# A change to a kernel

A Trainium2 kernel in raw Bass. Each change is traced through the code before it is run; then its result is given, and at the end why.

## The inputs

From the reference program:

~~~python
D_MODEL = 1024
BATCH = 1
SEQ = 256
DEPTH = 2
N_A_LAYERS = DEPTH // 2
N_B_LAYERS = DEPTH - N_A_LAYERS
CHUNK = 128
GMLP_WIDTH = 2 * D_MODEL
GMLP_GROUPS = 16
GMLP_GROUP_DIM = GMLP_WIDTH // GMLP_GROUPS
N_HEADS = 16
HEAD_DIM = D_MODEL // N_HEADS
Q_BLOCK = 128
FFN_HIDDEN = -(-8 * D_MODEL // (3 * 256)) * 256
EPS = 1e-6
CHUNK_2 = 64
HEAD_DIM_2 = 64
ROPE_THETA = 10000.0
D_FF = 2816
DSA_Q_BLOCK = 32
A_HEADS = D_MODEL // (4 * HEAD_DIM_2)
A_VDIM = 2 * HEAD_DIM_2
B_HEADS = D_MODEL // (2 * HEAD_DIM_2)
IDX_HEADS = 8
IDX_DIM = 32
TOPK_MAX = 256
C_HEADS = D_MODEL // HEAD_DIM_2
C_LEFT_CHUNKS = 8
MAX_REL = 256
REL_TABLE = MAX_REL + CHUNK_2
MIX_WIDTH = A_HEADS * A_VDIM + B_HEADS * HEAD_DIM_2
EVEN_SIZES = (2 * A_HEADS * HEAD_DIM_2, 2 * A_HEADS * HEAD_DIM_2, A_HEADS * A_VDIM,
              B_HEADS * HEAD_DIM_2, B_HEADS * HEAD_DIM_2, B_HEADS * HEAD_DIM_2,
              IDX_HEADS * IDX_DIM, IDX_DIM, IDX_HEADS)
EVEN_PROJ = sum(EVEN_SIZES)
def setup_inputs(seed=0):
    out = dict(first_inputs(seed))
    for name, value in second_inputs(seed + 1).items():
        if name != "x":
            out[name + "_2"] = value
    return out
def setup_inputs(seed=0):
    import zlib
    import numpy as np
    out = dict(_drawn_inputs(seed))
    spreads = {}
    factors = {'a_b_in': 5.176,
     'a_ln_g': 4.747,
     'a_ln_b': 52.954,
     'kv_ada_b': 2.995,
     'k_norm_g': 4.038,
     'b_q_norm_g': 3.518,
     'even_subln_2': 60.931,
     'odd_rel_bias_2': 5.204,
     'norm_g_2': 2.816}
    for name, (base, spread) in spreads.items():
        noise = np.random.default_rng([zlib.crc32(name.encode()), seed]).standard_normal(out[name].shape)
        drawn = base * np.exp(spread * noise) if base else spread * noise
        out[name] = __import__('jax').numpy.asarray(drawn.astype(out[name].dtype))
    for name, factor in factors.items():
        out[name] = (out[name] * factor).astype(out[name].dtype)
    return out
~~~

## The kernel

This version passes the check below. Parts that the changes do not touch are left out, as marked.

~~~python
from contextlib import ExitStack
import numpy as np
import concourse.bass as bass
from concourse import mybir
F32 = mybir.dt.float32
F32R = mybir.dt.float32r
ALU = mybir.AluOpType
ACT = mybir.ActivationFunctionType
AX_X = mybir.AxisListType.X
D = 1024
T = 256
F = 2816
# ... lines 13 to 17 left out
NRAW, NW = 7, 4
# ... lines 19 to 22 left out
    def add(name, src, lead, kt, groups, first=0):
        out.append((name, kt, [[(src, lead, g)] if isinstance(g, list) else g for g in groups], first))
# ... lines 25 to 71 left out
    out, at = [], 0
# ... lines 73 to 77 left out
def stream():
    main = []
    for name, kt, groups, first in projections():
        for gi, parts in enumerate(groups, first):
            parts = list(parts)
            for k0, k in k_pieces(kt) if width(parts) > 128 else [(0, kt)]:
                main.append(("mm", parts, k0, k, width(parts), (name, gi)))
    def piece(src, lead, c, at):
        return ("ada", [(src, lead, cols(256 * c, 256))], 0, 8, 256, at + c)
    ada = [piece("ada_w", (0,), c, 0) for c in range(24)]
    ada += [piece("kv_ada_w", (), c, 48) for c in range(8)]
# ... lines 89 to 95 stand in the diff
        for (a0, b0), (a1, b1) in zip(marks, marks[1:]):
            if a0 <= i < a1 and given < b0 + -(-(i + 1 - a0) * (b1 - b0) // (a1 - a0)):
                items.append(ada.pop(0))
                given += 1
    assert not ada
    items.append(("rows", [("x", (0,), cols(0, 1024))], 0, 2, 1024, "x"))
    items += [("rows", [("norm_g_2", (l,), cols(0, 1024))], 0, 1, 48, ("gains", l)) for l in range(2)]
    out, off = [], 0
    for kind, parts, k0, k, n, tag in items:
        out.append((kind, off, parts, k0, k, n, tag))
        off += 128 * k * n
# ... lines 107 to 120 left out
def constants():
# ... lines 122 to 128 left out
    def rope(d):
        inv = np.float32(10000.0) ** (-np.arange(0, d, 2, dtype=np.float32) / np.float32(d))
        ang = np.arange(T, dtype=np.float32)[None, :] * inv.astype(np.float32)[:, None]
        rows = p % (d // 2)
# ... lines 133 to 149 left out
NORMS = {"a_out": dict(hv=1, early=True, halve=False), "dn0": dict(hv=2, early=True, halve=False),
# ... lines 151 to 159 left out
        self.sem, self.n, self.at = sem, 0, {}
# ... lines 161 to 171 left out
    def wait_ge(self, signal, key):
        v = signal.value(key, self.counting)
        if v > self.seen.get(id(signal), 0):
            self.seen[id(signal)] = v
            self.e.wait_ge(signal.sem, v)
    def then_inc(self, ins, signal, key):
        signal.n += 1
        signal.at[key] = signal.n
        ins.then_inc(signal.sem, 1)
class Ring:
    def __init__(self, bufs):
        self.bufs, self.turn, self.place, self.ends, self.before = bufs, 0, {}, {}, {}
# ... lines 184 to 187 left out
        before = self.before[key] = self.ends.get(i)
        self.ends[i] = end
        return self.bufs[i], before
    def of(self, key):
        return self.bufs[self.place.get(key, 0)]
# ... lines 193 to 196 left out
def build(nc, c_d, w_d, col_d, cst_d, x_d, row_d, bs_d, ws_d, rel_d, out_d):
    ctx = ExitStack()
    with ctx:
# ... lines 200 to 207 left out
        at = [0]
# ... lines 209 to 224 left out
        hh = sb("hh", [128, 8, T], F32R)
# ... lines 226 to 253 left out
        xs = place("xs", [128, 2, D], F32, side)
        junk = [place(f"junk{i}", [128, 512], F32, side + 8192 + 2048 * i) for i in range(2)]
        out_t = place("out_t", [128, 8, T], F32, side)
        hf = place("hf", [128, 8, 128], F32, side + 12288)
# ... lines 258 to 306 left out
        PRE = {"a_out": ("pre_ffn_g", 0, 4, 3), "dn0": ("kv_norm_g", 0, 13, 12), "q": ("pre_mix_g", 1, 7, 6),
               "o": ("pre_ffn_g", 1, 10, 9)}
        DER = {key: n for n, key in enumerate(["first", "a_out", "dn0", "q", "o"] + [("row", n) for n in ("a_out", "dn0", "o", "dn1")])}
        def inputs_of(name):
            if name in PRE:
                return der[:, DER[name], :], modcols(PRE[name][3])
            return pcols("norm_g", PLAIN[name]), None
        PLAIN = {"dn1": 0, "dn2": 2, "even_out": 4, "dn3": 6, "dn4": 8, "odd_out": 10}
        STAT, OVER = {"y": 0, "x": 4}, {"y": 8, "x": 9}
        RY, RX = OVER["y"], OVER["x"]
        def sums(name, m, o):
            return ss[:, list(NORMS).index(name), m, o:o + 1]
# ... lines 319 to 335 left out
        pairs = Ring([Pair(0), Pair(1), Pair(2)])
        fillp = Ring([Pair(0)])
        misc = Ring([bank[6], bank[7]])
# ... lines 339 to 345 left out
        of_group = {}
# ... lines 347 to 353 left out
        s_wh, s_wl, s_ada = signal("weight_hi"), signal("weight_lo"), signal("ada_taken")
        s_mm, s_stat, s_aux = signal("weights_multiplied"), signal("squares_summed"), signal("side_matmuls")
        s_sc, s_tr, s_pv = signal("scores"), signal("turned"), signal("values")
        s_hi, s_lo = signal("x_hi"), signal("x_lo")
        s_cact, s_sq, s_root, s_bias = signal("cact"), signal("squares"), signal("root"), signal("half_sums")
        s_gate, s_sideact = signal("gate"), signal("side_act")
        s_exp, s_pt = signal("exp"), signal("turned_copied")
        s_rs, s_mod, s_x, s_y = signal("rs"), signal("mod"), signal("x_new"), signal("y_scaled")
# ... lines 362 to 364 left out
        for name, gi in of_group:
# ... lines 366 to 428 left out
                    pass
            later.clear()
        FOX_NEEDS = [(16, 0, "second"), (16, 5, "own")]
        EVEN_NEEDS = [(8, 0, "b")]
        ODD_NEEDS = [(16, 0, "second"), (16, 5, "own")]
        def fox_rate(i):
            return i % 5 < 4
        def even_rate(i):
            return 3 if i < 9 else 1
        def odd_rate(i):
            return 1
# ... lines 440 to 446 stand in the diff
        def tensor_program(e):
            q = Queue(e)
            def mm(out, lhsT, rhs, start, stop):
                return e.matmul(out, lhsT, rhs, start=start, stop=stop, skip_group_check=True)
            def weights(j):
                kind, off, parts, k0, kt, n, tag = items[pieces[j]]
                w_h = wh[j % NW][:, 0:kt * n].rearrange("p (k n) -> p k n", k=kt)
                w_l = low[pieces[j] % NRAW][:, 0:kt * n].rearrange("p (k n) -> p k n", k=kt)
                return w_h, w_l, k0, kt, n
            def group(name, gi, src, end, ring=pairs, between=None):
                js = of_group[(name, gi)]
                pair, before = ring.begin((name, gi), end)
                hi, lo, key = src
                for j in js:
                    if between and j == js[1]:
                        between()
                    w_h, w_l, k0, kt, n = weights(j)
# ... lines 464 to 467 left out
                    def ready(s, k):
                        for half in range(2):
                            q.wait_ge(s, key(k0 + k, half))
                    if before and j == js[0]:
                        q.wait_ge(*before)
                    q.wait_ge(s_wh, j)
                    if j == js[-1]:
                        for m in range(nm):
                            for k in range(kt):
# ... lines 477 to 480 left out
                                q.wait_ge(s_wl, j)
                                ins = product(m, k, w_l, hi, False, k == kt - 1)
                            if m == nm - 1:
                                q.then_inc(ins, s_mm, (name, gi, "end"))
                                s_mm.at["piece", j] = s_mm.n
                            yield
                    else:
                        for k in range(kt):
# ... lines 489 to 491 left out
                            q.wait_ge(s_wl, j)
# ... lines 493 to 497 left out
                            if k == kt - 1:
                                q.then_inc(ins, s_mm, ("piece", j))
                            yield
            def row_products(name, gi, j, k, m, src, ring):
                js = of_group[(name, gi)]
                hi, lo, key = src
                w_h, w_l, k0, kt, n = weights(j)
                out = ring.of((name, gi)).rows[:, m, 0:n]
                at = k0 + k
                cols_ = slice(128 * m, 128 * m + 128)
                q.wait_ge(s_wh, j)
                q.wait_ge(s_hi, key(at, m))
                mm(out, hi[:, at, cols_], w_h[:, k, :], j == js[0] and k == 0, False)
                q.wait_ge(s_wl, j)
                mm(out, hi[:, at, cols_], w_l[:, k, :], False, False)
                q.wait_ge(s_lo, key(at, m))
                last = j == js[-1] and k == kt - 1
                ins = mm(out, lo[:, at, cols_], w_h[:, k, :], False, last)
                if last:
                    q.then_inc(ins, s_mm, (name, gi, m))
                    if m == 1:
# ... lines 519 to 524 stand in the diff
                    q.wait_ge(*before)
            def row_group(name, gi, src, end, ring=pairs, between=None, upto=None):
                js = of_group[(name, gi)]
                row_begin(name, gi, end, ring)
                for j in js[:upto]:
                    if between and j == js[1]:
                        between()
                    kt = items[pieces[j]][4]
                    if j == js[-1]:
                        for m in range(2):
                            for k in range(kt):
                                row_products(name, gi, j, k, m, src, ring)
                            yield
                    else:
                        for k in range(kt):
# ... lines 540 to 547 left out
            def rows(*args, **kw):
                run(row_group(*args, **kw))
            def tile_by_tile(name, gi, js, src, at=()):
                at = dict(at)
                n = 0
                for m in range(2):
                    for j in js:
                        for k in range(items[pieces[j]][4]):
                            for work in at.pop(n, ()):
                                work()
                            row_products(name, gi, j, k, m, src, pairs)
                            n += 1
                for step in sorted(at):
                    for work in at[step]:
                        work()
            def h(v):
                return hh, hl, lambda k, m: ("h", v, k, m)
            def hid(v):
                return hidh, hidl, lambda k, m: ("hid", v, k // 4, m)
            def stats(name):
                b, before = misc.begin(("stat", name), (s_root, name))
                q.wait_ge(s_set, "ones")
                for i in range(8):
                    q.wait_ge(s_sq, (name, i))
                    sq = ta.of(("sq", name, i // 4))[:, i % 4, :]
                    q.then_inc(mm(b[:, 0:T], ones, sq, i == 0, i == 7), s_stat, (name, i))
            def turn_h(hv, m, c, src, ready):
# ... lines 575 to 581 left out
                q.then_inc(ins, s_aux, ("hT", hv, m, c))
            def turning(name, m, c):
                def work():
                    o = NORMS[name]
                    if o["early"]:
                        turn_h(o["hv"], m, c, xs, (s_x, ("xs", name, m, c)))
                    else:
                        turn_h(o["hv"] or 14, m, c, x, (s_x, (name, m, c)))
                return work
            def tail(name, src):
                js = of_group[(name, 1)][-2:]
                n = sum(items[pieces[j]][4] for j in js)
                first, then = (2 * n, 2 * n + 1) if NORMS[name]["early"] else (n + 5, n + 6)
                tile_by_tile(name, 1, js, src, {first: [turning(name, 0, 0)], then: [turning(name, 0, 1)]})
# ... lines 596 to 603 stand in the diff
                tail(name, src)
            def gain_row(name):
                for c in range(2):
                    b, before = misc.begin(("row", name, c), (s_sideact, ("row", name, c)))
                    if before:
                        q.wait_ge(*before)
                    q.wait_ge(s_side, ("diagonal", name))
                    dg = tb.of(("row", name))[:, :, :].rearrange("p a (b t) -> p (a b) t", b=2)
                    for i in range(4):
                        ins = mm(b[:, 128 * i:128 * i + 128], ones, dg[:, 4 * c + i, :], i == 0, True)
                    q.then_inc(ins, s_aux, ("row", name, c))
            def rs_row(name):
                b, before = misc.begin(("rs", name), (s_side, ("rs", name)))
# ... lines 617 to 621 left out
                q.then_inc(ins, s_aux, ("rs", name))
            def turn_hid(f, i):
                s = tb.of(("hid", f, i))[:, :, :].rearrange("p (a b) t -> p a (b t)", a=2)
                for m in range(2):
# ... lines 626 to 631 left out
                    q.then_inc(ins, s_aux, ("hidT", f, i, m))
# ... lines 633 to 649 left out
            def small_tiles(key, ring, lhsT, rhs, of, end):
                for n in range(2):
# ... lines 652 to 659 left out
                    q.then_inc(ins, s_aux, (key, n))
# ... lines 661 to 723 left out
            def even_fill():
# ... lines 725 to 733 left out
                for n in range(2):
# ... lines 735 to 739 left out
                    q.then_inc(ins, s_aux, ("oa", n))
# ... lines 741 to 846 left out
            for qb in (1, 0):
                nk = 128 * (qb + 1)
                for jj in (0, 1):
                    used = [pairs.begin(("ix", qb, jj, n), (s_sideact, ("rl", qb, 4 * jj + 2 * n + 1))) for n in range(2)]
                    for j in range(4):
# ... lines 852 to 855 left out
                        q.then_inc(ins, s_aux, ("ix", qb, 4 * jj + j))
# ... lines 857 to 890 left out
        class Ahead:
# ... lines 892 to 924 left out
            def steps(self, name, gi, mode):
                js = of_group[(name, gi)]
                for j in js:
                    self.upto(j)
                    kt, n = items[pieces[j]][4:6]
# ... lines 930 to 934 left out
        def scalar_program(e):
            q = Queue(e)
            def make(i, part, parts):
# ... lines 938 to 943 left out
                if j >= NW:
                    q.wait_ge(s_mm, ("piece", j - NW))
                q.then_inc(e.activation(wh[j % NW][:, c], raw[i % NRAW][:, c], ACT.Copy), s_wh, (j, part))
# ... lines 947 to 956 left out
            def first_root():
# ... lines 958 to 960 left out
                q.then_inc(e.activation(root[:, :], b[:, 0:T], ACT.Sqrt, bias=eps[:, 0:1], scale=1.0 / D), s_root, "x0")
            def first_h(tiles):
                for m in tiles:
                    s = tb.of(("h", 0, m - m % 2))
                    q.wait_ge(s_y, ("h", 0, m))
                    q.then_inc(e.activation(hh[:, m, :], s[:, m % 4, :], ACT.Identity, bias=modcols(0)[:, m:m + 1]), s_hi, ("h", 0, m, 1))
                    s_hi.at["h", 0, m, 0] = s_hi.n
            def half_square(key, src, m, half):
                name, which = key
                o = STAT[which] + half
                q.then_inc(e.activation(junk[half][:, :], src, ACT.Square, accum_out=sums(name, m, o)), s_sq, (*key, m, half))
            def half_bias(key, m):
                name, which = key
                halved = which == "y" and NORMS[name]["halve"]
                q.wait_ge(s_set, "eps")
                q.wait_ge(s_sq, (*key, m, 0))
                o = STAT[which]
                q.then_inc(e.activation(sums(name, m, o + 2), sums(name, m, o), ACT.Identity, bias=(eps4 if halved else eps)[:, 0:1],
                                        scale=(4.0 if halved else 1.0) / D), s_bias, (*key, m))
            def root_of(key, m):
                name, which = key
                halved = which == "y" and NORMS[name]["halve"]
                o = STAT[which]
                q.wait_ge(s_bias, (*key, m))
                q.wait_ge(s_sq, (*key, m, 1))
                q.then_inc(e.activation(sums(name, m, o + 3), sums(name, m, o + 1), ACT.Sqrt, bias=sums(name, m, o + 2),
                                        scale=(4.0 if halved else 1.0) / D), s_root, (*key, m))
            def y_square(name, g, m):
                q.wait_ge(s_mm, (name, g, m))
                half_square((name, "y"), bank_of(name, g, m), m, g)
            def y_first(name):
                for m in range(2):
                    y_square(name, 0, m)
                    half_bias((name, "y"), m)
            def hi_of(hv, m, c):
                if hv == 3:
                    q.wait_ge(s_mm, (H_FREE[3], 1, m))
                    src = h3[:, m, 4 * c:4 * c + 4, :]
                else:
                    src = hf[:, 4 * c:4 * c + 4, :]
                q.wait_ge(*hf_done(hv, m, c))
# ... lines 1002 to 1034 stand in the diff
                        q.wait_ge(s_aux, ("hT", 14, m, 1))
                        q.then_inc(e.activation(out_t[:, 4:8, 128 * m:128 * m + 128],
                                                misc.of(("hT", 14, m, 1))[:, :].rearrange("p (c t) -> p c t", c=4), ACT.Copy),
                                   s_sideact, ("out", m))
            def gain_row(name, before):
                for c in range(2):
                    q.wait_ge(s_aux, ("row", name, c))
                    if before:
                        q.wait_ge(s_y, (before, 1, 1))
                    q.then_inc(e.activation(gain[:, 512 * c:512 * c + 512], misc.of(("row", name, c))[:, :], ACT.Copy),
                               s_sideact, ("row", name, c))
            def hid_hi(hv, i):
                nt = 4 if i < 5 else 2
                for m in range(2):
                    q.wait_ge(s_aux, ("hidT", hv - 1, i, m))
                    b = misc.of(("hidT", hv - 1, i, m))[:, 0:128 * nt].rearrange("p (c t) -> p c t", c=nt)
                    q.then_inc(e.activation(hidh[:, 4 * i:4 * i + nt, 128 * m:128 * m + 128], b, ACT.Copy), s_hi, ("hid", hv, i, m))
# ... lines 1052 to 1056 left out
            def ffn(f, name, before=None):
                t, dn = str(f), "dn" + str(f)
                scaled = not NORMS[name]["early"]
                for i in range(6):
# ... lines 1061 to 1071 left out
                    for m in range(2):
                        q.wait_ge(s_mm, (*gate, m))
                        kw = {}
                        if scaled:
                            q.wait_ge(s_rs, (name, "x", m))
                            kw = dict(scale=sums(name, m, RX))
                        q.then_inc(e.activation(a[:, m, 0:128 * nt], pairs.of(gate).rows[:, m, 0:128 * nt], ACT.Silu, **kw),
# ... lines 1079 to 1083 left out
            def head_squares(key, ring=pairs):
# ... lines 1085 to 1087 left out
                q.wait_ge(s_mm, (name, gi, "end"))
# ... lines 1089 to 1091 left out
            def head_roots(key, ring=misc, scale=1.0 / 64):
# ... lines 1093 to 1095 left out
                for n in range(2):
                    q.wait_ge(s_aux, (key, n))
                    b = ring.of((key, n)).rearrange("p (m t) -> p m t", m=2)
                    q.then_inc(e.activation(s[:, 2 * n:2 * n + 2, :], b, ACT.Ln, bias=eps[:, 0:1], scale=scale), s_root, (key, n))
                q.wait_ge(s_root, (key, 1))
                q.then_inc(e.activation(s[:, :, :], s[:, :, :], ACT.Exp, scale=-0.5), s_sideact, ("hn", key))
            def rope_copy(name, gi, end, ring=pairs):
# ... lines 1103 to 1105 left out
                q.wait_ge(s_mm, (name, gi, "end"))
                q.then_inc(e.activation(ta.of((key,))[:, :, :], ring.of((name, gi)).tiles, ACT.Copy), s_sq, (key,))
            def scaled_rows(key, dst, name, gi, rc, ring=pairs):
                for n in range(2):
                    q.wait_ge(s_mm, (name, gi, n))
                    q.wait_ge(s_rs, (rc, "x", n))
                    q.then_inc(e.activation(dst[:, n, :], ring.of((name, gi)).rows[:, n, :], ACT.Copy, scale=sums(rc, n, RX)),
                               s_sideact, ("v", key, n))
            def gate_sigmoid(g, ring):
                q.wait_ge(s_mm, (("gate", "gate1")[g], 0, "end"))
                q.then_inc(e.activation(gT[:, 4 * g:4 * g + 4, :], ring.of((("gate", "gate1")[g], 0)).tiles, ACT.Sigmoid),
                           s_gate, ("gate", g))
            def attention(kind, us, fill, rate, needs, split):
                later = []
                def exps(u):
                    for s in range(len(u["subs"])):
# ... lines 1122 to 1127 left out
                        q.then_inc(e.activation(pb[:, 0:nk], Sb.of(key)[:, 0:nk], ACT.Exp, scale=-1.0, bias=st[:, k, 0:1],
# ... lines 1129 to 1142 left out
            def tile_hi(hv, tile, src, ready):
                q.wait_ge(s_mm, last_mm(H_FREE[hv]))
                q.wait_ge(*ready)
                q.then_inc(e.activation(hh[:, tile, :], src, ACT.Copy), s_hi, ("h", hv, tile, 1))
# ... lines 1147 to 1158 left out
            def waiting(kind, hv, src):
# ... lines 1160 to 1232 left out
            def gelu_u(g):
# ... lines 1234 to 1238 left out
                for m in range(4):
                    ins = e.activation(a[:, m, :], pairs.of(("a_u", g)).tiles[:, m, :], ACT.Gelu_apprx_tanh,
                                       bias=colat("a_b_u", 4 * g + m))
# ... lines 1242 to 1254 left out
            def values(key, name, gi, dst):
                for m in range(2):
                    q.wait_ge(s_mm, (name, gi, m))
                    q.then_inc(e.activation(dst[:, m, :], pairs.of((name, gi)).rows[:, m, :], ACT.Copy), s_sideact, (key, m))
# ... lines 1259 to 1265 left out
            q.then_inc(e.activation(lf[1][:, :], lf[1][:, :], ACT.Exp, scale=-1.0), s_sideact, "lf_exp")
            q.wait_ge(s_sideact, "lf_exp")
            q.then_inc(e.activation(lf[1][:, :], lf[1][:, :], ACT.Ln, bias=1.0), s_sideact, "lf_ln")
# ... lines 1269 to 1286 left out
            q.wait_ge(s_aux, "lam")
            q.then_inc(e.activation(el, misc.of("lam")[:, 0:2], ACT.Exp), s_sideact, "lam")
# ... lines 1289 to 1302 left out
            for qb in (1, 0):
                nk = 128 * (qb + 1)
                for j in range(8):
# ... lines 1306 to 1308 left out
                    q.wait_ge(s_aux, ("ix", qb, j))
                    p = pairs.of(("ix", qb, j // 4, j % 4 // 2))
                    q.then_inc(e.activation(s[:, 0:nk], p.rows[:, j % 2, 0:nk], ACT.Relu), s_sideact, ("rl", qb, j))
# ... lines 1312 to 1336 left out
        def vector_program(e):
# ... lines 1338 to 1342 left out
            def make(i, part, parts):
# ... lines 1344 to 1361 left out
                q.wait_ge(s_wh, (j, part))
                q.then_inc(tt(low[i % NRAW][:, c], r[:, c], wh[j % NW][:, c], ALU.subtract), s_wl, (j, part))
                s_wl.at[j] = s_wl.n
            ahead = Ahead(make)
            def scaled(key, gains, sec, add_one):
                q.wait_ge(s_mod, ("sec", sec))
                q.wait_ge(s_ld["col"], 0)
                q.then_inc(stt(der[:, DER[key], :], modcols(sec), 1.0 if add_one else 0.0, gains, ALU.add, ALU.mult),
                           s_side, ("der", key))
            def first_h_of(j, acols, ready):
                q.wait_ge(s_rs, "x0")
# ... lines 1373 to 1376 left out
                for m in (2 * j, 2 * j + 1):
                    o = s[:, m % 4, :]
                    q.then_inc(stt(o, xT[:, m, :], acols[:, m:m + 1], rsx[:, :], ALU.mult, ALU.mult), s_y, ("h", 0, m))
                for m in (2 * j, 2 * j + 1):
                    q.wait_ge(s_hi, ("h", 0, m, 1))
                    q.then_inc(stt(hl[:, m, :], s[:, m % 4, :], modcols(0)[:, m:m + 1], hh[:, m, :], ALU.add, ALU.subtract),
                               s_lo, ("h", 0, m, 1))
                    s_lo.at["h", 0, m, 0] = s_lo.n
            def y_gain(name, g, m):
                key = ("yg", name, m)
                if g == 0:
                    _, before = tb.begin(key, (s_x, (name, m, 1)))
                    if before:
                        q.wait_ge(*before)
                if "row" in NORMS[name]:
                    q.wait_ge(s_gain, name)
                else:
                    q.wait_ge(s_sideact, ("row", name, 1))
                q.wait_ge(s_sq, (name, "y", m, g))
                q.then_inc(tt(tokens(tb.of(key))[:, 512 * g:512 * g + 512], bank_of(name, g, m), gain[:, 512 * g:512 * g + 512],
                              ALU.mult), s_y, (name, g, m))
            def y_first(name):
                for m in range(2):
                    y_gain(name, 0, m)
            def over_root(key, m):
                name, which = key
# ... lines 1403 to 1409 stand in the diff
                    k = slice(4 * c, 4 * c + 4)
                    b = misc.of(("hT", hv, m, c))[:, :].rearrange("p (c t) -> p c t", c=4)
                    o = h3[:, m, k, :] if hv == 3 else hf[:, k, :]
                    key = ("hf", hv, m, c)
                    if shift is None:
                        q.then_inc(tt(o, b, along(acols[:, k]), ALU.mult), s_y, key)
                    else:
                        q.then_inc(tt(o, b, along(acols[:, k]), ALU.mult), s_side, key)
                        q.wait_ge(s_side, key)
                        q.then_inc(tt(o, o, along(shift[:, k]), ALU.add), s_y, key)
                if hv != 3:
                    lo_parts(hv, m)
            def lo_parts(hv, m):
                for c in range(2):
                    k = slice(4 * c, 4 * c + 4)
                    o = h3[:, m, k, :] if hv == 3 else hf[:, k, :]
                    q.wait_ge(s_hi, ("h", hv, 4 * c, m))
                    t = slice(128 * m, 128 * m + 128)
                    q.then_inc(tt(hl[:, k, t], o, hh[:, k, t], ALU.subtract), s_lo, ("h", hv, 4 * c, m))
                    for i in range(4 * c, 4 * c + 4):
                        s_lo.at["h", hv, i, m] = s_lo.n
                last_hf[0] = (s_lo, ("h", hv, 7, m))
            last_hf = [None]
            def new_x(name, m):
                over_root((name, "y"), m)
                q.wait_ge(s_rs, (name, "y", m))
                for c in range(2):
                    f = slice(512 * c, 512 * c + 512)
                    q.wait_ge(s_y, (name, c, m))
                    q.then_inc(stt(x[:, m, f], tokens(tb.of(("yg", name, m)))[:, f], sums(name, m, RY), x[:, m, f],
                                   ALU.mult, ALU.add), s_x, (name, m, c))
            def modulated(name):
                src, i, scale, shift = PRE[name]
# ... lines 1443 to 1452 stand in the diff
                    if o["hv"] is None:
                        q.wait_ge(s_aux, ("hT", 14, m, 0))
                        q.then_inc(e.tensor_copy(out_t[:, 0:4, 128 * m:128 * m + 128],
# ... lines 1456 to 1471 stand in the diff
                q.wait_ge(*before)
                q.wait_ge(s_side, ("der", ("row", name)))
                q.wait_ge(s_ld["cst"], 0)
                q.then_inc(tt(s[:, :, :].rearrange("p a (b t) -> p (a b) t", b=2), bc4(ident, 8), along(der[:, DER["row", name], :]), ALU.mult),
                           s_side, ("diagonal", name))
            def rs_diagonal(name):
                q.wait_ge(*last_hf[0])
                for m in range(2):
                    q.wait_ge(s_rs, (name, "x", m))
                    ins = e.tensor_scalar(root[:, 128 * m:128 * m + 128], ident, sums(name, m, RX), None, ALU.mult)
                q.then_inc(ins, s_side, ("rs_diagonal", name))
            def rs_row(name):
                q.wait_ge(s_aux, ("rs", name))
                q.then_inc(e.tensor_copy(rsx[:, :], misc.of(("rs", name))[:, 0:T]), s_side, ("rs", name))
            def hid_lo(hv, i):
                nt = 4 if i < 5 else 2
                for m in range(2):
                    q.wait_ge(s_hi, ("hid", hv, i, m))
                    b = misc.of(("hidT", hv - 1, i, m))[:, 0:128 * nt].rearrange("p (c t) -> p c t", c=nt)
                    f, t = slice(4 * i, 4 * i + nt), slice(128 * m, 128 * m + 128)
                    q.then_inc(tt(hidl[:, f, t], b, hidh[:, f, t], ALU.subtract), s_lo, ("hid", hv, i, m))
# ... lines 1493 to 1498 stand in the diff
                scaled = not NORMS[name]["early"]
                for i in range(6):
                    n = 512 if i < 5 else 256
                    gate = ("gu" + t, 2 * i if i < 5 else 10)
                    up = ("gu" + t, 2 * i + 1) if i < 5 else gate
                    ahead.group(*gate, between=(lambda: hid_lo(f + 1, i - 1)) if i else None)
                    if i < 5:
                        ahead.group(*up)
                    a = tokens2(ta.of(("gu", f, i)))
                    s, before = tb.begin(("hid", f, i), (s_aux, ("hidT", f, i, 1)))
                    if before:
                        q.wait_ge(*before)
                    s = tokens2(s)
                    for m in range(2):
                        q.wait_ge(s_gate, ("gu", f, i, m))
                        q.wait_ge(s_mm, (*up, m))
                        u = pairs.of(up).rows[:, m, 512 - n:512]
                        if scaled:
                            q.wait_ge(s_rs, (name, "x", m))
# ... lines 1518 to 1524 left out
            def head_scale(key, gcol, dst, ring=pairs):
                name, gi = (key[:-1], int(key[-1])) if key[:4] == "kv_k" else (key, 0)
                q.wait_ge(s_sideact, ("hn", key))
                q.then_inc(stt(dst, ring.of((name, gi)).tiles, gcol, tb.of((key,))[:, :, :], ALU.mult, ALU.mult), s_side, ("qk", key))
            def head_begin(key):
                tb.begin((key,), (s_side, ("qk", key)))
            def rope(name, gi, kind, nt, dst, scale, ring=misc):
# ... lines 1532 to 1538 left out
                q.then_inc(stt(dst, a[:, 0:nt, :], scale, bc4(rope_tab["cos" + kind], nt), ALU.mult, ALU.mult), s_side, (key, "cos"))
                for n in range(2):
                    w = min(2, nt - 2 * n)
                    q.wait_ge(s_aux, (key, n))
                    b = ring.of((key, n))[:, 0:256 * w].rearrange("p (m t) -> p m t", m=w)
                    q.then_inc(stt(s[:, 2 * n:2 * n + w, :], b, scale, bc4(rope_tab["sin" + kind], w), ALU.mult, ALU.mult),
# ... lines 1545 to 1547 left out
            def attention(kind, us, fill, rate, needs, mask, split):
# ... lines 1549 to 1566 left out
                def normalise(u):
# ... lines 1568 to 1576 left out
                    else:
# ... lines 1578 to 1580 left out
                        q.then_inc(e.tensor_scalar(p1[:, 0:nk], p1[:, 0:nk], st[:, ks[1], 2:3], nlam, ALU.mult, ALU.mult),
# ... lines 1582 to 1591 left out
            def lo_of(hv, tile, src):
                q.wait_ge(s_hi, ("h", hv, tile, 1))
                q.then_inc(tt(hl[:, tile, :], src, hh[:, tile, :], ALU.subtract), s_lo, ("h", hv, tile, 1))
                s_lo.at["h", hv, tile, 0] = s_lo.n
            def split_fox(u):
# ... lines 1597 to 1600 left out
                q.then_inc(tt(gT[:, tile, :], o_r.of(("fox", "o", tile))[:, 0:T], gT[:, tile, :], ALU.mult), s_side, ("fox", "o", tile))
# ... lines 1602 to 1689 left out
            def odd_q(g, ring):
                q.wait_ge(s_mm, ("oq", g, "end"))
                q.wait_ge(s_side, ("rs", "dn4"))
                q.then_inc(stt(oq[:, 4 * g:4 * g + 4, :], ring.of(("oq", g)).tiles, 0.125, bc4(rsx[:, :]), ALU.mult, ALU.mult),
                           s_side, ("oq", g))
            def odd_k(g, ring):
                q.wait_ge(s_mm, ("ok", g, "end"))
                q.then_inc(tt(ok[:, 4 * g:4 * g + 4, :], ring.of(("ok", g)).tiles, bc4(rsx[:, :]), ALU.mult), s_side, ("ok", g))
# ... lines 1698 to 1715 left out
            q.then_inc(e.reciprocal(rsx[:, :], root[:, :]), s_rs, "x0")
# ... lines 1717 to 1719 left out
            def first_h(j):
# ... lines 1721 to 1723 left out
                q.then_inc(stt(der[:, 0, c], modcols(1)[:, c], 1.0, pcols("pre_mix_g", 0)[:, c], ALU.add, ALU.mult), s_side, ("der0", j))
# ... lines 1725 to 1732 left out
            def spatial_bias(g):
                q.wait_ge(s_ld["bs"], 0)
                for n in range(2 * g, 2 * g + 2):
                    q.wait_ge(s_aux, ("bias", n))
# ... lines 1737 to 1740 left out
                    q.then_inc(ins, s_side, ("bias", n))
            for g in range(4):
# ... lines 1743 to 1747 left out
                q.wait_ge(s_mm, ("a_v", g, "end"))
                q.then_inc(tt(s[:, :, :].rearrange("p (a b) t -> p a (b t)", a=2), pairs.of(("a_v", g)).rows,
                              bc4(binr[:, 512 * g:512 * g + 512], 2), ALU.add), s_side, ("a_v", g))
                if g == 0:
                    q.wait_ge(s_ld["ws"], 0)
                    q.wait_ge(s_ld["cst"], 0)
                    q.then_inc(tt(wsT[:, :, :], wsT[:, :, :], bc4(tri[:, :], 16), ALU.mult), s_side, "tri")
# ... lines 1755 to 1764 left out
            for a in range(2):
                q.then_inc(e.tensor_scalar(v[:, a, :], v[:, a, :], mv[:, a, 0:1], rstd[:, a:a + 1], ALU.subtract, ALU.mult),
# ... lines 1767 to 1769 left out
            q.wait_ge(s_side, ("bias", 3))
            for n in range(4):
                q.wait_ge(s_aux, ("sp", n))
# ... lines 1773 to 1778 left out
            for g in range(4):
# ... lines 1780 to 1785 left out
                q.then_inc(tt(s[:, :, :], ta.of(("a_u", g))[:, :, :], spt[:, 4 * g:4 * g + 4, :], ALU.mult), s_prod, ("hid0", g))
                q.wait_ge(s_hi, ("hid", 0, g, 0))
                q.then_inc(tt(hidl[:, 4 * g:4 * g + 4, :], s[:, :, :], hidh[:, 4 * g:4 * g + 4, :], ALU.subtract), s_lo, ("hid", 0, g, 0))
# ... lines 1789 to 1798 left out
            q.wait_ge(s_mm, ("kv_f", 0, "end"))
            q.then_inc(e.tensor_scalar(lf[0][:, :], pairs.of(("kv_f", 0)).tiles[:, 0, :], colat("b_f"), None, ALU.add), s_side, "lf")
# ... lines 1801 to 1804 left out
            q.then_inc(e.tensor_tensor_scan(dT[:, :], ones[:, 0:1].to_broadcast([128, T]), lf[2][:, :], 0.0, ALU.mult, ALU.add),
# ... lines 1806 to 1812 left out
            q.then_inc(e.tensor_scalar(qg, colat("q_norm"), 0.125, None, ALU.mult), s_side, "qg")
# ... lines 1814 to 1824 left out
            lo_parts(3, 0)
            k_scale(1)
            lo_parts(3, 1)
            ahead.group("q", 0)
            head_begin("q")
            ahead.group("gate", 0, between=lambda: head_scale("q", qg, qT[:, 0:4, :]))
            diagonal("o", pcols("post_mix_g", 1), 8)
            fill = Fill(fox_fill())
            attention("fox", units("fox"), fill, fox_rate, FOX_NEEDS, lambda u: (cmask("causal", u["qb"]), []), split_fox)
            fill.finish()
            lp = col[0:64, COL["lam"]:COL["lam"] + 4].rearrange("p (a b) -> p a b", b=2)
            q.then_inc(tt(prod, lp[:, :, 0], lp[:, :, 1], ALU.mult), s_side, "prod")
            q.then_inc(e.tensor_scalar(sub8, colat("subln"), 1.0 - LAMBDA_INIT, None, ALU.mult), s_side, "sub8")
# ... lines 1838 to 1843 stand in the diff
            boundary("dn1")
            ffn(2, "dn1")
            boundary("dn2")
            rs_diagonal("dn2")
            ahead.group("av", 0)
            rs_row("dn2")
            q.wait_ge(s_side, ("rs", "dn2"))
            for name in ("cos32", "sin32", "cos64", "sin64"):
                q.then_inc(tt(rope_tab[name], C(name), rsx[:, :], ALU.mult), s_side, ("tab", name))
            ahead.group("idx", 0)
            def idx_rest():
                rope("idx", 0, "32", 3, ix[:, :, :], 1.0)
                q.wait_ge(s_aux, "iw")
                for n in range(2):
                    q.then_inc(e.tensor_scalar(iw[:, n, :], misc.of("iw")[:, 128 * n:128 * n + 8], sums("dn2", n, RX), 0.0625,
# ... lines 1859 to 1910 left out
        def sync_program(e):
# ... lines 1912 to 1915 left out
            for i, (kind, off, parts, k0, kt, n, tag) in enumerate(items):
                if i >= NRAW:
                    q.wait_ge(*taken(i - NRAW))
                src = w_d[off:off + 128 * kt * n].rearrange("(p f) -> p f", p=128)
                e.dma_start(raw[i % NRAW][:, 0:kt * n], src).then_inc(s_raw[i % NRAW].sem, 16)
            ov_d = out_d.rearrange("(k p) t -> p k t", p=128)
            for m in range(2):
                t = slice(128 * m, 128 * m + 128)
                q.wait_ge(s_y, ("hf", 14, m, 0))
# ... lines 1925 to 1928 left out
        def pool_program(e):
# ... lines 1930 to 1942 left out
            def gain_row(name, before):
                q.wait_ge(s_y, (before, 1, 1))
# ... lines 1945 to 1952 left out
            q.wait_ge(s_mm, last_mm("dn4"))
# ... lines 1954 to 1960 left out
        s_out.at = {"all": 64}
        s_gain.at = {name: 16 * (n + 1) for n, name in enumerate(name for name in NORMS if "row" in NORMS[name])}
# ... lines 1963 to 1987 left out
    for kind, off, parts, k0, kt, n, tag in items:
        blocks = []
        for src, lead, g in parts:
# ... lines 1991 to 2045 left out
~~~

## The check

Each version is built for the chip and then run in the instruction-level simulator with its race detector on. The run must end, and the outputs must be finite and agree with the reference within bounds. A version can fail by a data race, a semaphore race, a deadlock, NaN or inf, wrong values, a read of memory that it has not written, or a refusal by the build. The simulator fills memory that was never written with NaN and refuses most reads of bytes that still belong to an earlier tile.

## Change 1, to the kernel above

~~~diff
--- before.py
+++ after.py
@@ -89,7 +89,7 @@
     ada += [piece("ada_w", (1,), c, 24) for c in range(24)]
     items = [ada[4], ada[0], ada[5], ada[1], main[0], ada[6], ada[2], ada[7], ada[3], main[1]]
     ada, main = ada[8:], main[2:]
-    marks = [(0, 0), (4, 0), (22, 12), (56, 32), (74, 44), (100, 48)]
+    marks = [(0, 0), (4, 0), (18, 12), (26, 12), (52, 32), (60, 32), (73, 44), (82, 44), (92, 48)]
     given = 0
     for i, m in enumerate(main):
         items.append(m)
@@ -440,7 +440,9 @@
         def hf_done(hv, m, c):
             if hv == 14 and c:
                 return s_sideact, ("out", m)
-            return (s_sideact if hv in (1, 2, 5) and c else s_y), ("hf", hv, m, c)
+            if hv in (1, 2, 5) and c:
+                return s_hi, ("h", hv, 7, m)
+            return s_y, ("hf", hv, m, c)
         def bank_of(name, g, m):
             ring = fillp if g == 0 and name in ("o", "even_out", "odd_out") else pairs
             return ring.of((name, g)).rows[:, m, :]
@@ -519,6 +521,31 @@
                         s_mm.at["piece", j] = s_mm.at[name, gi, "end"] = s_mm.n
                 elif m == 1 and k == kt - 1:
                     q.then_inc(ins, s_mm, ("piece", j))
+            def first_rows(name, gi, m, src):
+                js = of_group[(name, gi)]
+                hi, lo, key = src
+                cols_ = slice(128 * m, 128 * m + 128)
+                for j in js:
+                    w_h, w_l, k0, kt, n = weights(j)
+                    out = pairs.of((name, gi)).rows[:, m, 0:n]
+                    for k in range(kt):
+                        q.wait_ge(s_wh, j)
+                        q.wait_ge(s_hi, key(k0 + k, m))
+                        mm(out, hi[:, k0 + k, cols_], w_h[:, k, :], j == js[0] and k == 0, False)
+                        q.wait_ge(s_wl, j)
+                        ins = mm(out, hi[:, k0 + k, cols_], w_l[:, k, :], False, False)
+                for j in js:
+                    w_h, w_l, k0, kt, n = weights(j)
+                    out = pairs.of((name, gi)).rows[:, m, 0:n]
+                    for k in range(kt):
+                        q.wait_ge(s_lo, key(k0 + k, m))
+                        ins = mm(out, lo[:, k0 + k, cols_], w_h[:, k, :], False, j == js[-1] and k == kt - 1)
+                    if j == js[-1]:
+                        q.then_inc(ins, s_mm, (name, gi, m))
+                        if m == 1:
+                            s_mm.at["piece", j] = s_mm.at[name, gi, "end"] = s_mm.n
+                    elif m == 1:
+                        q.then_inc(ins, s_mm, ("piece", j))
             def row_begin(name, gi, end, ring=pairs):
                 pair, before = ring.begin((name, gi), end)
                 if before:
@@ -596,8 +623,14 @@
             def head(name, to, gi, end):
                 row_begin(to, gi, end)
                 both = [turning(name, 1, c) for c in range(2)]
-                tile_by_tile(to, gi, of_group[(to, gi)], h(NORMS[name]["hv"]),
-                             {8: both} if NORMS[name]["early"] else {5: both[:1], 6: both[1:]})
+                src = h(NORMS[name]["hv"])
+                if NORMS[name]["early"]:
+                    first_rows(to, gi, 0, src)
+                    for work in both:
+                        work()
+                    first_rows(to, gi, 1, src)
+                else:
+                    tile_by_tile(to, gi, of_group[(to, gi)], src, {5: both[:1], 6: both[1:]})
             def out_groups(name, src, after_first=None):
                 rows(name, 0, src, (s_y, (name, 0, 1)), between=after_first)
                 rows(name, 1, src, (s_y, (name, 1, 1)), upto=-2)
@@ -1002,33 +1035,45 @@
                 q.then_inc(e.activation(hh[:, 4 * c:4 * c + 4, 128 * m:128 * m + 128], src, ACT.Copy), s_hi, ("h", hv, 4 * c, m))
                 for k in range(4 * c, 4 * c + 4):
                     s_hi.at["h", hv, k, m] = s_hi.n
-            def shifted(name, hv, m):
-                q.wait_ge(s_aux, ("hT", hv, m, 1))
+            def shifted_hi(name, m, c):
+                hv = NORMS[name]["hv"]
+                q.wait_ge(s_aux, ("hT", hv, m, c))
                 acols, shift = inputs_of(name)
                 q.wait_ge(s_side, ("der", name))
-                if hf_taken[0]:
-                    q.wait_ge(*hf_taken[0])
-                b = misc.of(("hT", hv, m, 1))
+                if c:
+                    q.wait_ge(s_y, ("hf", hv, m, c))
+                b = misc.of(("hT", hv, m, c))
                 for i in range(4):
-                    k = 4 + i
-                    ins = e.activation(hf[:, k, :], b[:, 128 * i:128 * i + 128], ACT.Identity, bias=shift[:, k:k + 1], scale=acols[:, k:k + 1])
-                q.then_inc(ins, s_sideact, ("hf", hv, m, 1))
-                hf_taken[0] = (s_lo, ("h", hv, 7, m))
-            hf_taken = [None]
+                    k = 4 * c + i
+                    q.then_inc(e.activation(hh[:, k, 128 * m:128 * m + 128], b[:, 128 * i:128 * i + 128], ACT.Identity,
+                                            bias=shift[:, k:k + 1], scale=acols[:, k:k + 1]), s_hi, ("h", hv, k, m))
+            def x_squares(name, m):
+                for c in range(2):
+                    q.wait_ge(s_x, (name, m, c))
+                    half_square((name, "x"), x[:, m, 512 * c:512 * c + 512], m, c)
+                    if c == 0:
+                        half_bias((name, "x"), m)
+                root_of((name, "x"), m)
+            def early_boundary(name):
+                y_square(name, 1, 0)
+                root_of((name, "y"), 0)
+                x_squares(name, 0)
+                y_square(name, 1, 1)
+                shifted_hi(name, 0, 0)
+                root_of((name, "y"), 1)
+                shifted_hi(name, 0, 1)
+                x_squares(name, 1)
+                for c in range(2):
+                    shifted_hi(name, 1, c)
             def boundary(name):
+                if NORMS[name]["early"]:
+                    return early_boundary(name)
                 hv = NORMS[name]["hv"]
                 for m in range(2):
                     y_square(name, 1, m)
                     root_of((name, "y"), m)
                     if hv is not None:
-                        for c in range(2):
-                            q.wait_ge(s_x, (name, m, c))
-                            half_square((name, "x"), x[:, m, 512 * c:512 * c + 512], m, c)
-                            if c == 0:
-                                half_bias((name, "x"), m)
-                        root_of((name, "x"), m)
-                        if NORMS[name]["early"]:
-                            shifted(name, hv, m)
+                        x_squares(name, m)
                         for c in range(2):
                             hi_of(hv, m, c)
                     else:
@@ -1403,7 +1448,7 @@
                 q.wait_ge(s_root, (*key, m))
                 q.then_inc(e.reciprocal(sums(name, m, OVER[which]), sums(name, m, STAT[which] + 3)), s_rs, (*key, m))
             def h_parts(hv, m, acols, shift):
-                for c in range(1 if hv in (1, 2, 5) else 2):
+                for c in range(2):
                     q.wait_ge(s_aux, ("hT", hv, m, c))
                     if c == 0 and hv != 3 and last_hf[0]:
                         q.wait_ge(*last_hf[0])
@@ -1443,10 +1488,46 @@
                 scaled(name, pcols(src, i), scale, True)
                 q.wait_ge(s_side, ("der", name))
                 q.wait_ge(s_mod, ("sec", shift))
+            def scaled_x(name, m):
+                over_root((name, "x"), m)
+                q.wait_ge(s_rs, (name, "x", m))
+                for c in range(2):
+                    f = slice(512 * c, 512 * c + 512)
+                    q.then_inc(e.tensor_scalar(xs[:, m, f], x[:, m, f], sums(name, m, RX), None, ALU.mult), s_x, ("xs", name, m, c))
+            def shifted(name, m, c):
+                hv = NORMS[name]["hv"]
+                q.wait_ge(s_aux, ("hT", hv, m, c))
+                if last_hf[0]:
+                    q.wait_ge(*last_hf[0])
+                if c == 0:
+                    q.wait_ge(s_hi, ("h", hv, 3, m))
+                acols, shift = inputs_of(name)
+                b = misc.of(("hT", hv, m, c))
+                for i in range(4):
+                    k = 4 * c + i
+                    ins = e.tensor_scalar(hf[:, k, :], b[:, 128 * i:128 * i + 128], acols[:, k:k + 1], shift[:, k:k + 1], ALU.mult, ALU.add)
+                q.then_inc(ins, s_y, ("hf", hv, m, c))
+            def early_boundary(name):
+                hv = NORMS[name]["hv"]
+                y_gain(name, 1, 0)
+                new_x(name, 0)
+                scaled_x(name, 0)
+                shifted(name, 0, 1)
+                y_gain(name, 1, 1)
+                shifted(name, 0, 0)
+                new_x(name, 1)
+                for c in range(2):
+                    q.wait_ge(s_y, ("hf", hv, 0, c))
+                lo_parts(hv, 0)
+                scaled_x(name, 1)
+                shifted(name, 1, 1)
+                shifted(name, 1, 0)
+                q.wait_ge(s_y, ("hf", hv, 1, 0))
+                lo_parts(hv, 1)
             def boundary(name):
                 o = NORMS[name]
-                if name in PRE:
-                    modulated(name)
+                if o["early"]:
+                    return early_boundary(name)
                 for m in range(2):
                     y_gain(name, 1, m)
                     new_x(name, m)
@@ -1456,16 +1537,8 @@
                                                  misc.of(("hT", 14, m, 0))[:, :].rearrange("p (c t) -> p c t", c=4)),
                                    s_y, ("hf", 14, m, 0))
                         continue
-                    if o["early"]:
-                        over_root((name, "x"), m)
-                        q.wait_ge(s_rs, (name, "x", m))
-                        for c in range(2):
-                            f = slice(512 * c, 512 * c + 512)
-                            q.then_inc(e.tensor_scalar(xs[:, m, f], x[:, m, f], sums(name, m, RX), None, ALU.mult),
-                                       s_x, ("xs", name, m, c))
                     h_parts(o["hv"], m, *inputs_of(name))
-                    if not o["early"]:
-                        over_root((name, "x"), m)
+                    over_root((name, "x"), m)
             def diagonal(name, gains, sec):
                 scaled(("row", name), gains, sec, False)
                 s, before = tb.begin(("row", name), (s_aux, ("row", name, 1)))
@@ -1493,6 +1566,8 @@
             def out_groups(name, after_first=None):
                 ahead.group(name, 0, between=after_first)
                 y_first(name)
+                if name in PRE:
+                    modulated(name)
                 ahead.tail(name)
             def ffn(f, name, gains=None, sec=None):
                 t, dn = str(f), "dn" + str(f)
@@ -1838,6 +1913,7 @@
             q.wait_ge(s_sideact, "lam")
             q.then_inc(stt(nlam, el[:, 1:2], LAMBDA_INIT, el[:, 0:1], ALU.subtract, ALU.subtract), s_side, "nlam")
             y_first("o")
+            modulated("o")
             ahead.tail("o")
             boundary("o")
             ffn(1, "o", pcols("post_ffn_g", 1), 11)
~~~

### Trace

1. The hunks, in the diff's order.
 - `marks`: spreads the ada pieces differently among the main weight pieces.
 - `hf_done`: for hv 1, 2, 5 with c=1 the end of a misc bank becomes `s_hi ("h", hv, 7, m)`.
 - `first_rows`: new tensor function. All hi products of a token tile come first, then the lo products. It touches a `pairs` bank, `s_mm`, `hh` and `hl`.
 - `head`: early norms use `first_rows`, with the two turnings of m=1 between the tiles.
 - Scalar: `shifted` becomes `shifted_hi(name, m, c)`, which writes `hh` directly from the misc bank with one `s_hi` increment per k. `x_squares` is factored out and `early_boundary` is new.
 - Vector: `h_parts` always takes two c. `scaled_x`, `shifted` (writes `hf`, increments `s_y`) and `early_boundary` are new.
 - `boundary` on Vector loses `modulated` and the early branch. `modulated` moves into `out_groups`, and before `ahead.tail("o")`.

2. Marks. The old pairs reached 12, 32, 44, 48 ada pieces at main indices 22, 56, 74, 100. The new ones reach them at 18, 52, 73, 92, so every section arrives no later. At the last interval, i=91: ceil(10·4/10)=4, so 48 pieces are given and `assert not ada` holds, provided main has at least 92 pieces, which is fewer than before. `modulated` waits for `s_mod`, whose producers are left out. The earlier marks fit the earlier wait, but the exact position cannot be checked.

3. `first_rows`, a two-piece group. With m=0, the first product has start true only at `j == js[0] and k == 0`. Every later product has start false, so the bank's written-bits are cleared once. Hi·w_h, hi·w_l and lo·w_h are each summed once per k. At m=0 only `(name, gi, 0)` is incremented, at the last j. At m=1 the non-last pieces increment `("piece", j)`, and the last aliases piece and end to `s_mm.n`. The lo loop reads w_h again before that increment, so the weight slot is released after its last reader. The operands are the same kinds as in `row_products`. Nothing wrong here.

4. Could the crossed waits deadlock? At m=0:
 - Tensor ends the tail with turnings (0,0) and (0,1), each needing `xs`. Vector's `scaled_x(0)` needs Scalar's root of x, and `x_squares(0)` needs only `new_x(0)`.
 - Scalar then does `y_square(1,1)`, releasing Vector's `y_gain(1,1)`. Next, `shifted_hi(0,0)` needs hT(0,0).
 - Vector's `shifted(0,1)` needs hT(0,1), and its `shifted(0,0)` needs `s_hi` k=3 from Scalar.
 - Scalar's `root_of(y,1)` needs nothing later from Vector. Its `shifted_hi(0,1)` waits for `s_y ("hf", hv, 0, 1)`, given by Vector two calls earlier.
 - Tensor's m=0 `first_rows` waits for `s_lo`, which `lo_parts(hv, 0)` gives before `scaled_x(1)`. Turning (1,0) follows.
 No cycle appears in these lines.

5. Misc banks. `misc` has two banks, so hT(0,0) and hT(0,1) take one each.
 - For c=0, Scalar reads first: its k=3 increment precedes Vector's read through `q.wait_ge(s_hi, ("h", hv, 3, m))`. The bank ends at Vector's `s_y`.
 - For c=1, Vector reads first and Scalar waits for `s_y`. The bank ends at `s_hi` k=7, Scalar's last read.
 The two engines never meet in one bank, which the Trainium skill's PSUM page requires per bank and quadrant, reads against reads included.

6. `hf` between tiles. `hf` is [128, 8, 128], holding one token tile. For m=1, `shifted(1,1)` waits for `last_hf[0]`, which `lo_parts(hv, 0)` set to `(s_lo, ("h", hv, 7, 0))`. Those are Vector reads finished before the overwrite. The writes of `hf` for m=0 are waited on by the loop over c. For m=1 only `("hf", hv, 1, 0)` is waited on, but it is the later `s_y` increment on that in-order engine, so it covers (1,1).

7. Does `lo_parts` still wait for the whole of `hh` that it reads? Its lines are:
 `q.wait_ge(s_hi, ("h", hv, 4 * c, m))`
 `tt(hl[:, k, t], o, hh[:, k, t], ALU.subtract)` with `k = slice(4c, 4c+4)`.
 Under `hi_of`, one activation wrote four tiles and all four keys shared one count. Under `shifted_hi`, each k has its own activation and its own `then_inc(..., s_hi, ("h", hv, k, m))`. Let the count before m=0 be N. Keys 0..3 are N+1..N+4, and keys 4..7 are N+5..N+8.

8. c=0: the wait asks for N+1, but `shifted(name, 0, 0)` already waited for key 3, N+4, so all four tiles are complete. That half is covered.
 c=1: the wait asks for N+5. The subtraction reads `hh[:, 4:8, 0:128]`, whose tiles 5, 6, 7 are complete only at N+6, N+7, N+8. The strongest earlier `s_hi` wait on Vector is N+4.

9. Could another signal cover N+8 for m=0? Before `lo_parts(hv, 0)` Vector runs `new_x(name, 1)`, which waits for Scalar's `root_of((name, "y"), 1)`. Scalar issues that before `shifted_hi(name, 0, 1)`, so it gives nothing. The `s_y` waits are Vector's own. Scalar's next work, `x_squares(name, 1)`, is waited on only in `scaled_x(name, 1)`, after `lo_parts`. The misc bank end at key 7 is waited on by Tensor for hT(1,1), also later than this read. No printed order exists.

10. For m=1: the waits in `shifted(1,1)` and `shifted(1,0)` reach hT(1,1) and key 3. `lo_parts(hv, 1)` then waits for key 4, with keys 5..7 issued on Scalar straight afterwards. The gap is the same. Between the waits stands one Vector subtraction over 512 elements, against three more Scalar activations, so the accesses may overlap in time as well. A stale `hh` would also make `hl` wrong, but that depends on timing.

11. Remaining places. The `hh` overwrite follows all earlier readers, because hT(0,0) comes after the tail on Tensor, whose matmuls complete in order. `acols` and `shift` as [128,1] scalars are legal for both engines; `tensor_scalar` reads one PSUM tensor and writes SBUF. Scalar waits for `("der", name)`. `boundary` now reaches `h_parts` only for non-early norms.

12. Weighing: no deadlock, bank conflict or illegal operand was found. The certain fault is Vector's read of `hh[:, 5:8]` after a wait that covers tile 4 only, first met at the `a_out` boundary and repeated at the other early norms. The forecast is that the race detector reports Scalar's `hh` writes against Vector's read. Wrong values would be only a secondary possibility.

Verdict before the run: it fails with a data race (chance of passing: 9 in 100).

### Result

The version failed with a data race.

~~~text
RaceCondition: Single-core race (core 0)
READ(hh_68) without proper synchronization with prior op WRITE(hh_68) which is Activation instruction #91, but this READ is only synchronized with Activation instructions through #90.
Prior Instruction I-10317 : ACT Activation out=[dt.float32r@hh_68_set+1280:[[2048, 128], [1, 128]]] in=[dt.float32@pp3_set+128:[[1024, 128], [1, 128]], dt.float32@mod_78_set+29:[[112, 128], [1, 1]], dt.float32@der_81_set+13:[[80, 128], [1, 1]], 0] func=ActivationFunctionType.Identity  update:S[s_x_hi]++1
Current Instruction I-12805 : DVE TensorTensor wait:S[s_x_hi]>=17 out=[dt.float32r@hl_69_set+1024:[[2048, 128], [256, 4], [1, 128]]] in=[dt.float32@hf_101_set+512:[[1024, 128], [1, 512]], dt.float32r@hh_68_set+1024:[[2048, 128], [256, 4], [1, 128]]] op=AluOpType.subtract  update:S[s_x_lo]++1
~~~

## Trying a fix

Step 8 found it. With N = 12, Vector's wait `S[s_x_hi]>=17` is key 4; the write of Activation #91 at hh offset 1280 is tile 5, count 18. The read from 1024 spans tiles 4 to 7, so `lo_parts` needs key `4 * c + 3`, count 20.

~~~diff
--- before.py
+++ after.py
@@ -1469,5 +1469,5 @@
                     k = slice(4 * c, 4 * c + 4)
                     o = h3[:, m, k, :] if hv == 3 else hf[:, k, :]
-                    q.wait_ge(s_hi, ("h", hv, 4 * c, m))
+                    q.wait_ge(s_hi, ("h", hv, 4 * c + 3, m))
                     t = slice(128 * m, 128 * m + 128)
                     q.then_inc(tt(hl[:, k, t], o, hh[:, k, t], ALU.subtract), s_lo, ("h", hv, 4 * c, m))
~~~

Key `4 * c + 3` covers all four tiles for both token halves and every early norm. Under `hi_of` the four keys share one count, so other norms keep their waits. Scalar reaches key 7 needing only `("hf", hv, 0, 1)`, which Vector gives before `lo_parts`, so no cycle forms. The main remaining risk is a later fault hidden by the first, such as the moved `modulated` waits against the new `marks`. Chance of passing: 80 in 100.

The patched version passed the check.

The pass confirms the wait for key `4 * c + 3` in the simulator (the patched version was not run on a chip). It cures the order and gives up only Vector's chance to subtract before tiles 5 to 7 are written. The forecast's "needing only `("hf", hv, 0, 1)`" is false: Scalar also waits for `s_aux` of each turning and for `root_of` inputs, and at m=1 for `("hf", hv, 1, 1)`. The pass shows no deadlock from these.

## Why change 1 failed

Where several writes by one engine each raise the same semaphore, a wait on that semaphore covers their range only when its count reaches the last write of that range. In the passing kernel `hi_of` wrote four `hh` tiles with one activation and gave all four keys its count, so key `4 * c` stood for everything.

A chip could be harmed: the Trainium skill's page on the architecture calls unsynchronised access by two engines to the same memory a real hazard, and a stale `hh` tile gives a wrong `hl`. Not run.

The trace in hindsight. The forecast before the run was right, by the right cause. Steps 7 to 9 decided it.

Step 2 is false in "so every section arrives no later". The new marks hold at 12 pieces, beyond the first eight, from index 18 to 25. The sixteenth piece came at index 27 before (ceil(6·20/34)=4) and now comes at 29 (ceil(4·20/26)=4). The twentieth, thirty-sixth and fortieth also come later. Step 2 is also off on the last piece: by the rounding up, the forty-eighth came at index 93 before and now comes at 89 (ceil(8·4/10)=4), so 90 main pieces are enough for the `assert`, not 92.

Its doubt about `s_mod` and the length of main rested on left-out lines. The patched version's pass settles that for the simulator, along with the deadlock question of step 4.

To carry over. When one write with a shared semaphore count is split into several writes with a count each, check that every reader of the whole range is ordered after the last write, by its own wait for that key or by an earlier wait that reaches it. Here the c=0 half was already ordered by the wait for key 3 in `shifted`, and the c=1 half was not.
